# A change to a kernel

A Trainium2 kernel in Tile for eight cores. Each change is traced through the code before it is run; then its result is given, and at the end why.

## The inputs

From the reference program:

~~~python
D_MODEL = 1024
BATCH = 1
SEQ = 1024
DEPTH = 1
D_MIX = D_MODEL
D_SSM = D_MIX // 2
D_CONV = D_MIX - D_SSM
SSM_GROUP = 16
N_SSM_GROUPS = D_SSM // SSM_GROUP
SSM_STATE = 64
CONV_HEADS = 8
CONV_WIDTH = 3
D_FF = ((8 * D_MODEL // 3 + 127) // 128) * 128
FFN_CONV_WIDTH = 3
N_MOD = 6
D_IN_PROJ = D_SSM + 3 * D_CONV
EPS = 1e-6
DT_MIN = 1e-3
DT_MAX = 1e-1
LAMBDA_RE_MAX = -1e-4
kernel_name = 'hymba_s5_shortconv_convffn_adaln'
_first_inputs = setup_float32
~~~

The reference program's inputs, by name, type and shape, before any split over the cores:

~~~text
x: bfloat16 [1, 1024, 1024]
c: bfloat16 [1, 1024]
w_ada: bfloat16 [1, 1024, 6144]
b_ada: bfloat16 [1, 6144]
g_pre_mix: bfloat16 [1, 1024]
g_post_mix: bfloat16 [1, 1024]
w_in: bfloat16 [1, 1024, 2048]
ssm_lam_re: bfloat16 [1, 32, 64]
ssm_lam_im: bfloat16 [1, 32, 64]
ssm_log_step: bfloat16 [1, 32]
ssm_b_re: bfloat16 [1, 32, 64, 16]
ssm_b_im: bfloat16 [1, 32, 64, 16]
ssm_c_re: bfloat16 [1, 32, 16, 64]
ssm_c_im: bfloat16 [1, 32, 16, 64]
ssm_d: bfloat16 [1, 512]
glu_w: bfloat16 [1, 512, 512]
glu_b: bfloat16 [1, 512]
g_out_ssm: bfloat16 [1, 512]
conv_w: bfloat16 [1, 3, 512]
g_out_conv: bfloat16 [1, 512]
w_out: bfloat16 [1, 1024, 1024]
g_pre_ffn: bfloat16 [1, 1024]
g_post_ffn: bfloat16 [1, 1024]
w_up: bfloat16 [1, 1024, 5632]
ffn_conv_w: bfloat16 [1, 3, 5632]
w_down: bfloat16 [1, 2816, 1024]
~~~

## The kernel

This version passes the check below. Parts that the changes do not touch are left out, as marked.

~~~python
import math
from concourse import bass, mybir
ALL = ("core_a", "core_b", "hbm")
def input_shard_spec():
    return {
        "ssm_lam_re": (None, ALL, None),
        "ssm_lam_im": (None, ALL, None),
        "ssm_log_step": (None, ALL),
        "ssm_b_re": (None, ALL, None, None),
        "ssm_b_im": (None, ALL, None, None),
        "ssm_c_re": (None, ALL, None, None),
        "ssm_c_im": (None, ALL, None, None),
# ... lines 13 to 16 left out
def kernel(tc, ins, outs):
    nc = tc.nc
    bf = mybir.dt.bfloat16
    f32 = mybir.dt.float32
    i32 = mybir.dt.int32
    A = mybir.ActivationFunctionType
    O = mybir.AluOpType
    V, S, G, PE, SP = nc.vector, nc.scalar, nc.gpsimd, nc.tensor, nc.sync
    EPS = 1e-6
    NB, NC = 2, 64
# ... lines 27 to 34 left out
    ):
# ... lines 36 to 39 left out
        def big():
            return psa.tile([128, 512], f32, name="bigps")
        def warm(n):
            wps = psd.tile([128, 512], f32, name="dps")
            for _ in range(n):
                PE.matmul(wps[:], wrm[:, 0:128], wrm[:], start=True, stop=True)
        def mid(dt=f32, cols=512):
            return psb.tile([128, cols], dt, name="midps")
        mod1 = cst.tile([128, 8, 2], f32, name="mod1")
        mod2 = cst.tile([128, 8, 4], f32, name="mod2")
        xnT = [cst.tile([128, 8, 8, NC], bf, name=f"xnT{b}") for b in range(NB)]
        yT = [cst.tile([128, 8, NC], bf, name=f"yT{b}") for b in range(NB)]
        h2a = [cst.tile([128, 8, 8, NC], bf, name=f"h2a{b}") for b in range(NB)]
        quarter = lambda ts: [ts[q // 2][:].rearrange("p r k c -> p (r k c)")[:, 2048 * (q % 2) : 2048 * (q % 2) + 2048].rearrange("p (r c) -> p r c", r=8) for q in range(4)]
# ... lines 54 to 67 stand in the diff
        SP.dma_start(out=xa[:].unsqueeze(1), in_=ins["x"][0].rearrange("(i r) c -> i r c", r=8)[:, bass.ds(pid, 1), :])
        wav = ins["w_ada"][0].rearrange("(k p) n -> p k n", p=128)
        wada1 = early.tile([128, 8, 256], bf, name="wada1")
        for k in range(0, 8, 4):
            SP.dma_start(out=wada1[:, k : k + 4, :], in_=wav[:, k : k + 4, bass.ds(pid * 256, 256)])
        win = early.tile([128, 8, 4, 64], bf, name="win")
        wiv = ins["w_in"][0].rearrange("(k p) (q n) -> p k q n", p=128, q=4)
        vt = cst.tile([56, 128], bf, name="vt")
        SP.dma_start(out=vt[0:48, :], in_=ins["b_ada"][0].rearrange("(k p) -> k p", p=128))
        SP.dma_start(out=vt[48:56, :], in_=ins["g_pre_mix"][0].rearrange("(k p) -> k p", p=128))
        dcol = cst.tile([128, 1], bf, name="dcol")
        cwb = cst.tile([128, 3], bf, name="cwb")
        SP.dma_start(out=cwb[64:128, :], in_=ins["conv_w"][0].rearrange("t p -> p t"))
        for q in range(4):
            SP.dma_start(out=win[:, :, q, :], in_=wiv[:, :, q, bass.ds(pid * 64, 64)])
# ... lines 83 to 90 stand in the diff
        for g in range(2):
            SP.dma_start(out=dcol[64 * g : 64 * g + 64, :], in_=ins["ssm_d"][0].rearrange("(p o) -> p o", o=1))
        glub = cst.tile([1, 512], bf, name="glub")
        SP.dma_start(out=glub[:], in_=ins["glu_b"][0:1, :])
        gob = early.tile([40, 8, 128], bf, name="gob")
        for h, n in enumerate(["ssm", "conv"]):
            SP.dma_start(out=gob[:, :, 64 * h : 64 * h + 64], in_=ins["g_out_" + n][0:1, :].rearrange("o (r p) -> o r p", p=64).broadcast_to([40, 8, 64]))
        fv = cst.tile([64, 128], bf, name="fv")
        G.memset(fv[:], 0.0)
# ... lines 100 to 116 left out
        def load_wo(h, op):
            after(SP.dma_start(out=wo[64 * h : 64 * h + 64, :, :], in_=ins["w_out"][0, 512 * h : 512 * h + 512, :].rearrange("(r p) n -> p r n", p=64)), op)
        def load_ffn(op):
            wuv = ins["w_up"][0].rearrange("(k p) (q n) -> p k q n", p=128, q=2)
            for q in range(2):
                after(SP.dma_start(out=wu[:, :, q, :], in_=wuv[:, :, q, bass.ds(pid * 352, 352)]), op)
            after(SP.dma_start(out=wd[:, 0:2, :], in_=ins["w_down"][0, 0:256, :].rearrange("(k p) n -> p k n", p=128)), op)
            after(SP.dma_start(out=wd[0:96, 2, :], in_=ins["w_down"][0, 256:352, :]), op)
# ... lines 125 to 130 left out
        Wpt = early.tile([128, 2, 1216], bf, name="Wp")
# ... lines 132 to 136 left out
        Wp, Cp = blocks(Wpt), blocks(Cpt)
        Wd, Cd = diag(Wpt), diag(Cpt)
        idf = cst.tile([128, 128], f32, name="idf")
        G.memset(idf[:], 0.0)
        G.affine_select(out=idf[:], in_=idf[:], compare_op=O.not_equal, fill=1.0, base=0, pattern=[[-1, 128]], channel_multiplier=1)
        idb = cst.tile([128, 128], bf, name="idb")
        V.tensor_copy(idb[:], idf[:])
        wrm = early.tile([128, 512], bf, name="wrm")
        G.memset(wrm[:], 0.0)
        mhalf = cst.tile([128, 1], f32, name="mhalf")
        G.memset(mhalf[:], -0.5)
        NE, NCH = 9, NB * NC
# ... lines 149 to 158 left out
        epsc = cst.tile([128, 1], f32, name="epsc")
# ... lines 160 to 166 left out
        selr = early.tile([128, 8, 40], bf, name="selr")
        G.memset(selr[:], 0.0)
        self_ = cst.tile([128, 5], f32, name="self")
        V.tensor_reduce(out=self_[:, 0:4], in_=idf[:, 0:64].rearrange("p (j h) -> p j h", h=16), axis=mybir.AxisListType.X, op=O.add)
        V.tensor_reduce(out=self_[:, 4:5], in_=idf[:, 64:128], axis=mybir.AxisListType.X, op=O.add)
        for r in range(8):
            V.tensor_scalar_mul(selr[:, r, 5 * r : 5 * r + 5], self_[:], 1.0 / 64)
        pair = cst.tile([128, 128], f32, name="pair")
        with tc.collective(
            replica_groups=[list(range(8))],
            shared_outs=[t[:] for t in [mod1, mod2, *xnT, *yT, *h2a]],
            sems=2 + 3 * NB + 8,
        ) as cc:
            sem_m1, sem_m2 = cc.sems[0:2]
# ... lines 181 to 190 stand in the diff
            S.activation(xn[:], xa[:], A.Square, accum_out=ss[:])
            pf = cst.tile([128, 3, 2], f32, name="pf")
# ... lines 193 to 198 stand in the diff
            PE.transpose(cps0[:, 0:8], vt0[:], idb[0:8, 0:8])
            ctan = cst.tile([128, 8], f32, name="ctan")
            S.activation(ctan[:], cps0[:, 0:8], A.Tanh, scale=0.5)
            zr = cst.tile([128, 2], f32, name="zr")
            zi = cst.tile([128, 2], f32, name="zi")
            V.scalar_tensor_tensor(out=zi[:], in0=li, scalar=1.0 / TWO_PI, in1=stp[:], op0=O.mult, op1=O.mult)
# ... lines 205 to 208 left out
            V.scalar_tensor_tensor(out=csb[:], in0=ctan[:], scalar=1.0, in1=chalf[:], op0=O.add, op1=O.mult)
            mag = cst.tile([128, 2, NE], f32, name="mag")
            for q in range(2):
                V.tensor_scalar_mul(mag[:, q, :], itf[:, 0:NE], zr[:, q : q + 1])
# ... lines 213 to 221 stand in the diff
                    PE.matmul(mps[:, i : i + 1], wada1[:, k, 128 * i : 128 * i + 128], csb[:, k : k + 1], start=k == 0, stop=k == 7)
            modo = cst.tile([128, 6], f32, name="modo")
            S.copy(modo[:, 0:2], mps[:, 0:2])
# ... lines 225 to 230 left out
            for h in range(2):
                V.tensor_scalar_mul(xn[:, 512 * h : 512 * h + 512], xa[:, 512 * h : 512 * h + 512], rs[:])
            xo = early.tile([128, NB, 8, NC], bf, name="xo")
            xps = psa.tile([128, 8, 128], bf, name="bigps")
            for k in range(8):
                PE.transpose(xps[:, k, :], xn[:, 128 * k : 128 * k + 128], idb[:])
            wrap(anp[:].rearrange("p a q n -> p (a q n)"), 4 * NE, "b")
            trp = cst.tile([128, 2, 2, NE], f32, name="trp")
            S.activation(trp[:], anp[:], A.Sin, scale=SIN)
            V.tensor_copy(xo[:, 0, :, :], xps[:, :, 0:NC])
            S.copy(xo[:, 1, :, :], xps[:, :, NC : 2 * NC])
            inc = cc.remote_dma_broadcast_einops(xnT[0][:], xo[:, 0, :, :], remote_sem=sem_x[0], repeat="R p k c -> S p R k c")
# ... lines 243 to 248 stand in the diff
            S.copy(vc[:, 0:56], vps[:, 0:56])
            cw = cst.tile([128, 3], f32, name="cw")
            S.copy(cw[64:128, :], cwb[64:128, :])
            ang = early.tile([128, 2, 2, NCH], f32, name="ang")
# ... lines 253 to 261 stand in the diff
            tq = cst.tile([128, 8, 2], f32, name="tq")
            nr, den, fr, fi, u1, u2, u3, u4 = (tq[:, i, :] for i in range(8))
            ni = pw[:, 1, :, 7]
# ... lines 265 to 270 left out
            V.reciprocal(den, den)
# ... lines 272 to 293 left out
            bt1 = cst.tile([128, 2, 16], f32, name="bt1")
            bt2 = cst.tile([128, 2, 16], f32, name="bt2")
            def bc16(t):
                return t.unsqueeze(2).broadcast_to([128, 2, 16])
            bt3 = cst.tile([128, 2, 16], f32, name="bt3")
            bt4 = cst.tile([128, 2, 16], f32, name="bt4")
            V.tensor_mul(bt1[:], bnat[:, 0, :, :], bc16(fr))
# ... lines 301 to 303 left out
            V.tensor_sub(bb[:, 0, :, :], bt1[:], bt2[:])
            V.tensor_add(bb[:, 1, :, :], bt3[:], bt4[:])
            def outer(pws, n, vec):
                return (
                    pws.unsqueeze(3).broadcast_to([128, 2, n, 16]),
                    vec.unsqueeze(2).broadcast_to([128, 2, n, 16]),
                )
# ... lines 311 to 317 stand in the diff
                    P = slice(64 * gp, 64 * gp + 64)
                    (eng.tensor_sub if ri == 0 else eng.tensor_add)(Wd[P, ri, :, 0:8, 16 * gp : 16 * gp + 16], o1[P], o2[P])
            def in_bias():
                bps = mid()
                for t in range(2):
                    for k in range(8):
                        PE.matmul(bps[:, t : t + 1], win[:, k, 2 * t : 2 * t + 2, :].rearrange("p q n -> p (q n)"), sh1[:, k : k + 1], start=k == 0, stop=k == 7)
                bcol = cst.tile([128, 2], f32, name="bcol")
                return bcol, S.copy(bcol[:], bps[:, 0:2])
            def in_proj_a(b):
                pA = big()
                for k in range(8):
                    PE.matmul(pA[:], wi2[:, k, 0:128], xnT[b][:, :, k, :], start=k == 0, stop=k == 7)
                return pA
            def in_proj_b(b, pB=None, ks=range(8)):
                pB = pB or big()
# ... lines 334 to 347 stand in the diff
                if eng is V:
                    V.tensor_scalar_add(us[0:64, :, :], pAv[0:64, 0::2, :], bcol[0:64, 0:1])
                else:
                    S.activation(us[0:64, :, :], pAv[0:64, 0::2, :], A.Identity, bias=bcol[0:64, 0:1])
                S.activation(us[64:128, :, :], pAv[0:64, 1::2, :], A.Identity, bias=bcol[0:64, 0:1])
                return us
            def mixer_vec(b, pA, pB):
                cg = wk.tile([128, 512], bf, name="cg")
                S.activation(cg[64:128, :], pB[0:64, :], A.Identity, bias=bcol[0:64, 1:2])
                bg = wk.tile([128, 512], bf, name="bg")
                S.activation(bg[64:128, :], pA[64:128, :], A.Identity, bias=bcol[64:128, 0:1])
                return cg, bg
            def mixer_x(us):
                xp = mid()
                X = xp[:, 0:256].rearrange("p (q r c) -> p q r c", q=2, r=2)
                for q in range(2):
                    for ri in range(2):
                        for i in range(4):
                            PE.matmul(X[:, q, ri, :], BT[:, q, ri, i, :], us[:, i, :], start=i == 0, stop=i == 3)
                return X
            def mixer_scan(b, X):
# ... lines 369 to 377 left out
                for q in range(2):
                    for ri in range(2):
                        V.tensor_tensor_scan(Q[:, q, ri, 1 + NC * b : 1 + NC * b + NC], r8[:, q, :], t1[:, q, ri, :], Q[:, q, ri, NC * b : NC * b + 1], O.mult, O.add)
                yield
                Qb = Q[:, :, :, 1 + NC * b : 1 + NC * b + NC]
                t3 = w1.tile([128, 2, 2, NC], f32, name="t3")
                t4 = w1.tile([128, 2, 2, NC], f32, name="t4")
# ... lines 385 to 387 left out
                yield V.tensor_add(Sb[:, :, :, 1 + NC * b : 1 + NC * b + NC], t3[:], t4[:])
            def mixer_taps(us):
                yp = mid()
                Y = yp[:, 0:256].rearrange("p (j c) -> p j c", j=4)
                return Y
            def mixer_y(b, us, Y):
# ... lines 394 to 400 stand in the diff
            def mixer_p2(b, pB, cg):
                t0 = 512 * b
                return V.scalar_tensor_tensor(out=P2[64:128, 2 + t0 : 514 + t0], in0=pB[64:128, :], scalar=bcol[64:128, 1:2], in1=cg[64:128, :], op0=O.add, op1=O.mult)
            def mixer_conv(b):
                t0 = 512 * b
                cv = big()
                for t in range(3):
                    PE.matmul(cv[:].rearrange("p (s c) -> p s c", s=8), dgc[64:128, t, :], P2[64:128, t0 + t : t0 + t + 512].rearrange("p (c s) -> p s c", s=8), start=t == 0, stop=t == 2)
                return cv
            def mixer_out(b, Y, bg, cv):
                ysb = wk.tile([128, 8, NC], bf, name="ysb")
                S.activation(ysb[0:64, 0::2, :], Y[0:64, :, :], A.Gelu_apprx_tanh)
                S.activation(ysb[0:64, 1::2, :], Y[64:128, :, :], A.Gelu_apprx_tanh)
                prod = V.tensor_mul(ysb[64:128, :, :], bg[64:128, :].rearrange("p (s c) -> p s c", s=8), cv[64:128, :].rearrange("p (s c) -> p s c", s=8))
                inc = cc.remote_dma_broadcast_einops(yT[b][:], ysb[:], remote_sem=sem_y[b], rearrange="R p S c -> S p R c")
                cc.wait_inc(sem_y[b], inc, acquire=[yT[b][:]])
                return prod
            a1 = cst.tile([128, 8], f32, name="a1")
            s2 = cst.tile([128, 8], f32, name="s2")
# ... lines 420 to 426 stand in the diff
                S.copy(vc[:, 56:80], vps2[:, 0:24])
                mq = mid()
                for i in range(4):
                    for k in range(8):
                        PE.matmul(mq[:, i : i + 1], wada2[:, k, 128 * i : 128 * i + 128], csb[:, k : k + 1], start=k == 0, stop=k == 7)
                S.copy(modo[:, 2:6], mq[:, 0:4])
                inc = cc.remote_dma_broadcast_einops(mod2[:], modo[:, 2:6], remote_sem=sem_m2, repeat="R p f -> S p R f")
                cc.wait_inc(sem_m2, inc, acquire=[mod2[:]])
            def modulation2_use():
                V.tensor_add(mod[:, 16:48], mod2[:].rearrange("p r i -> p (r i)"), vc[:, 16:48])
                V.tensor_mul(a1[:], mod[:, 16:24], vc[:, 56:64])
                V.scalar_tensor_tensor(out=s2[:], in0=mod[:, 32:40], scalar=1.0, in1=vc[:, 64:72], op0=O.add, op1=O.mult)
                V.tensor_mul(a2[:], mod[:, 40:48], vc[:, 72:80])
# ... lines 440 to 446 stand in the diff
                for n in range(8):
                    PE.matmul(mp[:, 0:NC], onesm[:], sq[:, n, :], start=n == 0, stop=n == 7)
                rf = wk.tile([128, NC], f32, name="rf" + tag)
                S.activation(rf[:], mp[:, 0:NC], A.Sqrt, bias=epsc[:])
                r = wk.tile([128, NC], bf, name="r" + tag)
                with nc.allow_low_precision("row scale of a bf16 tensor"):
                    V.reciprocal(r[:], rf[:])
                return r
            def token_mix(b):
                y = yT[b]
                gp_ = mid()
                gate = gp_[:, 0:256].rearrange("p (m c) -> p m c", m=4)
                yg = wk.tile([128, 8, NC], bf, name="yg")
# ... lines 460 to 500 left out
                t = wk.tile([128, 8, NC], bf, name="to")
# ... lines 502 to 518 left out
                yield "rms 2"
                x1l = w1.tile([128, 2, 2, 4, 32], bf, name="x1l")
                for u in range(2):
                    G.tensor_copy(x1l[:, u], x1[:, :, 32 * u : 32 * u + 32].rearrange("p (q i) c -> p i q c", i=2))
                rp = mid()
                for u in range(2):
                    for i in range(2):
                        PE.matmul(rp[:, 256 * u + 128 * i : 256 * u + 128 * i + 128], x1l[:, u, i, :, :].rearrange("p q c -> p (q c)"), idb[:], start=True, stop=True)
                x1r[b] = wk.tile([128, 512], f32, name="x1r")
                S.copy(x1r[b][:], rp[:])
                yield "residual"
            pA0 = in_proj_a(0)
# ... lines 531 to 538 stand in the diff
                P = slice(64 * gp, 64 * gp + 64)
# ... lines 540 to 553 stand in the diff
                V.tensor_mul(p1[:], *outer(pw[:, 0], NE, (csel if ri == 0 else ncsel)[:, ri]))
                G.tensor_mul(p2[:], *outer(pw[:, 1], NE, csel[:, 1 - ri]))
# ... lines 556 to 573 stand in the diff
            next(scan0)
            lps = mid()
            for d in range(4):
                for par in range(2):
                    s0 = 7 - 2 * d - par if par else 7 - 2 * d
                    n = 0
                    for q in range(2):
# ... lines 581 to 642 stand in the diff
            till(1, "head scale")
            warm(2)
            till(0, "rms 1")
            till(1, "head spread")
            ups = mid()
            for q in range(2):
                for m in range(3):
                    w = 128 if m < 2 else 96
                    for k in range(8):
                        PE.matmul(ups[0:w, 3 * q + m : 3 * q + m + 1], wu[:, k, q, 128 * m : 128 * m + w], sh2b[:, k : k + 1], start=k == 0, stop=k == 7)
            ub = cst.tile([128, 6], f32, name="ub")
            uv, pv = (t.rearrange("p (q m) -> p q m", q=2) for t in (ub[:], ups[:, 0:6]))
            S.copy(uv[:, :, 0:2], pv[:, :, 0:2])
# ... lines 656 to 674 left out
            hs = late.tile([128, 6, 2 + 512 * NB], bf, name="hs")
            V.memset(hs[:, :, 0:2], 0.0)
            gt = [late.tile([128, 3, 512], bf, name=f"gt{b}") for b in range(NB)]
            ds = [late.tile([128, 4, 1024], bf, name=f"ds{b}") for b in range(NB)]
            cvs = {}
            ups_ = {}
            def ffn_mm(b, m, q):
                t0 = 512 * b
                w = 128 if m < 2 else 96
                up = big()
# ... lines 685 to 711 stand in the diff
                for i in range(2):
                    if k0 == 0:
                        dn[q, nh, i] = psd.tile([128, 512], f32, name="dps") if i else mid()
                    m = 2 * u + i
                    for k in range(k0, k1):
                        w = 128 if k < 2 else 96
                        PE.matmul(dn[q, nh, i][:], gt[b][0:w, k, 128 * m : 128 * m + 128], wd[0:w, k, 512 * nh : 512 * nh + 512], start=k == 0, stop=k == 2)
            incs = [0] * 4
            def down_send(q, nh):
# ... lines 721 to 727 stand in the diff
                    cc.wait_inc(sem_r[q], incs[q], acquire=[ys[q]])
            def down(q):
                for nh in range(2):
                    down_mm(q, nh, 0, 3)
                    down_send(q, nh)
            def total(q):
                sp = big()[:, 0:256]
                for r in range(8):
                    PE.matmul(sp, idb[:], ys[q][:, r, :], start=r == 0, stop=r == 7)
                return sp
            fs = {}
            def finish_a(q):
                sp = total(q)
# ... lines 741 to 747 stand in the diff
                b, u = divmod(q, 2)
                acc, t = fs.pop(q)
# ... lines 750 to 770 stand in the diff
            till(0, "residual")
            ffn_up(0, 1, 0)
            ffn_up(0, 2, 1)
            ffn_act(0, 1)
            till(1, "residual")
            ffn_up(0, 2, 0)
            A2L = late.tile([128, 2, 4, 32], f32, name="A2L")
            G.tensor_copy(A2L[:], a2[:].rearrange("p (q i) -> p i q", i=2).unsqueeze(3).broadcast_to([128, 2, 4, 32]))
            aps = mid()
            for i in range(2):
                PE.matmul(aps[:, 128 * i : 128 * i + 128], A2L[:, i, :, :].rearrange("p q c -> p (q c)"), idf[:], start=True, stop=True)
            a2r = cst.tile([128, 256], f32, name="a2r")
            ffn_up(1, 0, 1)
            ffn_act(0, 2)
            S.copy(a2r[:], aps[:, 0:256])
            ffn_up(1, 0, 0)
            down(0)
# ... lines 788 to 812 stand in the diff
~~~

## The check

Each version is built for the chip and then run in the instruction-level simulator with its race detector on. The run must end, and the outputs must be finite and agree with the reference within bounds. A version can fail by a data race, a semaphore race, a deadlock, NaN or inf, wrong values, a read of memory that it has not written, or a refusal by the build. The simulator fills memory that was never written with NaN and refuses most reads of bytes that still belong to an earlier tile. Tile gives a tile its slot at its first write; tiles of one tag take their slots in the order in which the code first writes them, while other ready work may be reordered; a deadlock over slots is found when the kernel is built.

## Change 1, to the kernel above

~~~diff
--- before.py
+++ after.py
@@ -54,14 +54,14 @@
         ys, fin = quarter(xnT), quarter(h2a)
         def act_load(out, in_):
             return S.dma_start(out=out, in_=in_)
+        vt0 = cst.tile([8, 128], bf, name="vt0")
+        act_load(vt0[:], ins["c"][0].rearrange("(k p) -> k p", p=128))
         prm = cst.tile([128, 3, 2], bf, name="prm")
         lsv = ins["ssm_log_step"][0:1, :].rearrange("o (q g) -> o g q", g=2)
         for g in range(2):
             act_load(prm[64 * g : 64 * g + 64, 2, :], lsv[:, g, :].broadcast_to([64, 2]))
         act_load(prm[:, 1, :], ins["ssm_lam_im"][0].rearrange("(q g) p -> (g p) q", g=2))
         act_load(prm[:, 0, :], ins["ssm_lam_re"][0].rearrange("(q g) p -> (g p) q", g=2))
-        vt0 = cst.tile([8, 128], bf, name="vt0")
-        act_load(vt0[:], ins["c"][0].rearrange("(k p) -> k p", p=128))
         bnat = cst.tile([128, 2, 2, 16], bf, name="bnat")
         cnat = cst.tile([64, 2, 2, 64], bf, name="cnat")
         xa = cst.tile([128, 1024], bf, name="xa")
@@ -83,8 +83,7 @@
         for r, n in enumerate(["re", "im"]):
             SP.dma_start(out=bnat[:, r, :, :], in_=ins["ssm_b_" + n][0].rearrange("(q g) p h -> (g p) q h", g=2))
         for r, n in enumerate(["re", "im"]):
-            for u in range(2):
-                SP.dma_start(out=cnat[:, r, u, :], in_=ins["ssm_c_" + n][0].rearrange("g h p -> (g h) p"))
+            SP.dma_start(out=cnat[:, r, :, :], in_= ins["ssm_c_" + n][0].rearrange("g h p -> (g h) p").unsqueeze(1).broadcast_to([64, 2, 64]))
         vt2 = cst.tile([24, 128], bf, name="vt2")
         for i, n in enumerate(["g_post_mix", "g_pre_ffn", "g_post_ffn"]):
             SP.dma_start(out=vt2[8 * i : 8 * i + 8, :], in_=ins[n][0].rearrange("(k p) -> k p", p=128))
@@ -181,10 +180,10 @@
             sem_x, sem_y, sem_h = (cc.sems[2 + NB * i : 2 + NB * i + NB] for i in range(3))
             sem_r, sem_f = cc.sems[8:12], cc.sems[12:16]
             TWO_PI = 2 * math.pi
-            def wrap(t, n, tag):
+            def wrap(t, n, tag, eng=V):
                 k = early.tile([128, n], i32, name="wrk" + tag)
-                V.tensor_copy(k[:], t)
-                V.tensor_sub(t, t, k[:])
+                eng.tensor_copy(k[:], t)
+                eng.tensor_sub(t, t, k[:])
             SIN = 2 * math.pi * (1 - 1e-6)
             xn = early.tile([128, 1024], bf, name="xn")
             ss = cst.tile([128, 1], f32, name="ss")
@@ -193,6 +192,9 @@
             stp = cst.tile([128, 2], f32, name="stp")
             V.tensor_copy(pf[:], prm[:])
             S.activation(stp[:], pf[:, 2, :], A.Exp)
+            V.tensor_scalar(out=ss[:], in0=ss[:], scalar1=1.0 / 1024, scalar2=EPS, op0=O.mult, op1=O.add)
+            rs = cst.tile([128, 1], f32, name="rs")
+            G.tensor_tensor(rs[:], ss[:], mhalf[:], op=O.pow)
             lr, li = pf[:, 0, :], pf[:, 1, :]
             V.tensor_scalar_min(lr, lr, -1e-4)
             cps0 = mid(bf, 128)
@@ -213,9 +215,6 @@
             mg = cst.tile([128, 2, NE], f32, name="mg")
             S.activation(mg[:], mag[:], A.Exp)
             wrap(zi[:], 2, "a")
-            V.tensor_scalar(out=ss[:], in0=ss[:], scalar1=1.0 / 1024, scalar2=EPS, op0=O.mult, op1=O.add)
-            rs = cst.tile([128, 1], f32, name="rs")
-            G.tensor_tensor(rs[:], ss[:], mhalf[:], op=O.pow)
             mps = mid()
             for i in range(2):
                 for k in range(8):
@@ -243,6 +242,7 @@
             cc.wait_inc(sem_x[0], inc, acquire=[xnT[0][:]])
             inc = cc.remote_dma_broadcast_einops(xnT[1][:], xo[:, 1, :, :], remote_sem=sem_x[1], repeat="R p k c -> S p R k c")
             cc.wait_inc(sem_x[1], inc, acquire=[xnT[1][:]])
+            junk = cst.tile([128, 1], f32, name="junk")
             vps = mid(bf, 128)
             PE.transpose(vps[:, 0:56], vt[:], idb[0:56, 0:56])
             vc = cst.tile([128, 80], f32, name="vc")
@@ -253,9 +253,9 @@
             for q in range(2):
                 G.tensor_scalar_mul(ang[:, 0, q, :], itf[:, NE:], zi[:, q : q + 1])
             G.tensor_scalar_add(ang[:, 1, :, :], ang[:, 0, :, :], 0.25)
-            dgc = cst.tile([128, 3, 128], bf, name="dgc")
-            for t in range(3):
-                G.tensor_scalar_mul(dgc[64:128, t, :], idf[64:128, :], cw[64:128, t : t + 1])
+            wrap(ang[:].rearrange("p a q n -> p (a q n)"), 4 * NCH, "c", G)
+            r8 = cst.tile([128, 2, NC], f32, name="r8")
+            G.tensor_copy(r8[:], mg[:, :, 0:1].broadcast_to([128, 2, NC]))
             pw = cst.tile([128, 2, 2, NE], f32, name="pw")
             V.tensor_mul(pw[:, 0, :, :], trp[:, 1, :, :], mg[:])
             V.tensor_mul(pw[:, 1, :, :], trp[:, 0, :, :], mg[:])
@@ -311,7 +311,7 @@
             for ri in range(2):
                 o1 = early.tile([128, 2, 8, 16], f32, name=f"o1{ri}")
                 o2 = early.tile([128, 2, 8, 16], f32, name=f"o2{ri}")
-                eng = G if ri else V
+                eng = V
                 eng.tensor_mul(o1[:], *outer(pw[:, 0, :, 1:9], 8, bb[:, ri]))
                 eng.tensor_mul(o2[:], *outer(pw[:, 1, :, 1:9], 8, bb[:, 1 - ri]))
                 for gp in range(2):
@@ -334,14 +334,25 @@
                 for k in ks:
                     PE.matmul(pB[:].rearrange("p (c r) -> p c r", r=8), wi2[:, k, 128:256], xnT[b][:, :, k, :].rearrange("p r c -> p c r"), start=k == 0, stop=k == 7)
                 return pB
-            warm(7)
+            xr = cst.tile([128, NB, 8, NC], bf, name="xr")
+            xps2 = psd.tile([128, 8, 128], bf, name="dps")
+            for k in range(8):
+                PE.transpose(xps2[:, k, :], xa[:, 128 * k : 128 * k + 128], idb[:])
+            gps = psd.tile([128, 8, 128], bf, name="dps")
+            for r in range(8):
+                PE.transpose(gps[0:40, r, :], selr[:, r, :], idb[:])
+            wps = mid()
+            for _ in range(4):
+                PE.matmul(wps[:], wrm[:, 0:128], wrm[:], start=True, stop=True)
             bcol, gate_op = in_bias()
+            for b in range(NB):
+                S.copy(xr[:, b, :, :], xps2[:, :, NC * b : NC * b + NC])
+            Gsel = cst.tile([40, 8, 128], bf, name="Gsel")
+            S.copy(Gsel[:], gps[0:40, :, :])
             load_wada2(gate_op)
             load_gw(gate_op)
             load_wo(0, gate_op)
             load_fv()
-            r8 = cst.tile([128, 2, NC], f32, name="r8")
-            G.tensor_copy(r8[:], mg[:, :, 0:1].broadcast_to([128, 2, NC]))
             def mixer_u(b, pA, eng):
                 us = wk.tile([128, 4, NC], bf, name="us")
                 pAv = pA[:].rearrange("p (s c) -> p s c", s=8)
@@ -394,7 +405,7 @@
                 cs = slice(NC * b, NC * b + NC)
                 for j in range(4):
                     for i in range(j + 1):
-                        PE.matmul(Y[:, j, :], LK[:, j - i, :], us[:, i, :], start=i == 0, stop=False)
+                        PE.matmul(Y[:, j, :], LK(j - i), us[:, i, :], start=i == 0, stop=False)
                     for q in range(2):
                         for ri in range(2):
                             PE.matmul(Y[:, j, :], Cp[:, q, ri, 1 + 2 * j : 3 + 2 * j, :].rearrange("p s n -> p (s n)"), Sb[:, q, ri, cs], start=False, stop=q == 1 and ri == 1)
@@ -420,7 +431,6 @@
             a2 = cst.tile([128, 8], f32, name="a2")
             sh2b = cst.tile([128, 8], bf, name="sh2b")
             yg_op = [None]
-            junk = cst.tile([128, 1], f32, name="junk")
             def modulation2():
                 vps2 = mid(bf, 128)
                 PE.transpose(vps2[:, 0:24], vt2[:], idb[0:24, 0:24])
@@ -440,7 +450,6 @@
                 V.tensor_copy(sh2b[:], mod[:, 24:32])
             bcn = lambda t: t.unsqueeze(2).broadcast_to([128, 8, NC])
             bct = lambda t: t.unsqueeze(1).broadcast_to([128, 8, NC])
-            xr = cst.tile([128, NB, 8, NC], bf, name="xr")
             x1r = [None, None]
             def inv_rms(sq, tag):
                 mp = mid()
@@ -531,8 +540,17 @@
             cps = mid(bf, 128)
             for r in range(2):
                 PE.transpose(cps[:, 64 * r : 64 * r + 64], cnat[:, r, :, :].rearrange("a u p -> a (u p)"), idb[0:64, 0:64])
-            pB0 = in_proj_b(0)
-            us0 = mixer_u(0, pA0, S)
+            BT = cst.tile([128, 2, 2, 4, 128], bf, name="BT")
+            def bt(ri):
+                ps = psb.tile([128, 2, 4, 128], bf, name="midps")
+                for q in range(2):
+                    for i in range(4):
+                        PE.transpose(ps[:, q, i, :], Wp[:, q, ri, 2 * i : 2 * i + 2, :].rearrange("p s n -> p (s n)"), idb[:])
+                return ps
+            bt0 = bt(0)
+            pB0 = in_proj_b(0, None, range(2))
+            bt1 = bt(1)
+            in_proj_b(0, pB0, range(2, 6))
             csel = cst.tile([128, 2, 2, 16], f32, name="csel")
             ncsel = cst.tile([128, 2, 2, 16], f32, name="ncsel")
             for gp in range(2):
@@ -540,14 +558,7 @@
                 for r in range(2):
                     S.copy(csel[P, r, :, :], cps[P, 64 * r : 64 * r + 64].rearrange("p (q g h) -> p q g h", q=2, g=2)[:, :, gp, :])
             S.mul(ncsel[:], csel[:], -1.0)
-            BT = cst.tile([128, 2, 2, 4, 128], bf, name="BT")
-            bps2 = [None, None]
-            for ri in range(2):
-                bps2[ri] = psb.tile([128, 2, 4, 128], bf, name="midps")
-                for q in range(2):
-                    for i in range(4):
-                        PE.transpose(bps2[ri][:, q, i, :], Wp[:, q, ri, 2 * i : 2 * i + 2, :].rearrange("p s n -> p (s n)"), idb[:])
-            wrap(ang[:].rearrange("p a q n -> p (a q n)"), 4 * NCH, "c")
+            us0 = mixer_u(0, pA0, S)
             for ri in range(2):
                 p1 = early.tile([128, 2, NE, 16], f32, name=f"p1{ri}")
                 p2 = early.tile([128, 2, NE, 16], f32, name=f"p2{ri}")
@@ -556,18 +567,28 @@
                 for gp in range(2):
                     P = slice(64 * gp, 64 * gp + 64)
                     G.tensor_sub(Cd[P, ri, :, ::-1, 16 * gp : 16 * gp + 16], p1[P], p2[P])
-            S.copy(BT[:, :, 0, :, :], bps2[0][:])
-            V.tensor_copy(BT[:, :, 1, :, :], bps2[1][:])
+            V.tensor_copy(BT[:, :, 1, :, :], bt1[:])
+            S.copy(BT[:, :, 0, :, :], bt0[:])
             trg = cst.tile([128, 2, 2, NCH], f32, name="trg")
             S.activation(trg[:], ang[:], A.Sin, scale=SIN)
             nsin = cst.tile([128, 2, NCH], f32, name="nsin")
             S.mul(nsin[:], trg[:, 0, :, :], -1.0)
+            S.activation(junk[:], epsc[:], A.Gelu_apprx_tanh)
             psin = trg[:, 0, :, :]
             pcos = trg[:, 1, :, :]
+            dgc = cst.tile([128, 3, 128], bf, name="dgc")
+            for t in range(3):
+                G.tensor_scalar_mul(dgc[64:128, t, :], idf[64:128, :], cw[64:128, t : t + 1])
+            for h in range(2):
+                c = slice(64 * h, 64 * h + 64)
+                G.tensor_scalar_mul(gob[:, :, c], gob[:, :, c], (32.0, 64.0)[h])
+            G.tensor_mul(Gsel[:], Gsel[:], gob[:])
+            X0 = mixer_x(us0)
+            in_proj_b(0, pB0, range(6, 8))
             cg0, bg0 = mixer_vec(0, pA0, pB0)
-            X0 = mixer_x(us0)
             pA1 = in_proj_a(1)
-            us1 = mixer_u(1, pA1, S)
+            dcf = cst.tile([128, 1], f32, name="dcf")
+            V.tensor_copy(dcf[:], dcol[:])
             scan0 = mixer_scan(0, X0)
             next(scan0)
             next(scan0)
@@ -581,62 +602,46 @@
                         for ri in range(2):
                             PE.matmul(lps[:, 128 * d + 64 * par : 128 * d + 64 * par + 64], Wp[:, q, ri, s0 : s0 + 2, :].rearrange("p s n -> p (s n)"), Cp[:, q, ri, 0, :], start=n == 0, stop=n == 3)
                             n += 1
-            LK = cst.tile([128, 4, 128], bf, name="LK")
-            S.copy(LK[:, 1:4, :].rearrange("p a b -> p (a b)"), lps[:, 128:512])
-            dcf = cst.tile([128, 1], f32, name="dcf")
-            V.tensor_copy(dcf[:], dcol[:])
-            V.scalar_tensor_tensor(out=LK[:, 0, :], in0=idf[:], scalar=dcf[:], in1=lps[:, 0:128], op0=O.mult, op1=O.add)
-            S.activation(junk[:], epsc[:], A.Gelu_apprx_tanh)
+            LK0 = cst.tile([128, 128], bf, name="LK0")
+            LK1 = cst.tile([128, 3, 128], bf, name="LK1")
+            LK = lambda d: LK1[:, d - 1, :] if d else LK0[:]
+            S.copy(LK1[:].rearrange("p a b -> p (a b)"), lps[:, 128:512])
+            V.scalar_tensor_tensor(out=LK0[:], in0=idf[:], scalar=dcf[:], in1=lps[:, 0:128], op0=O.mult, op1=O.add)
+            us1 = mixer_u(1, pA1, S)
             mixer_p2(0, pB0, cg0)
+            Y0 = mixer_taps(us0)
+            mixer_y(0, us0, Y0)
+            cv0 = mixer_conv(0)
+            load_wo(1, mixer_out(0, Y0, bg0, cv0))
             X1 = mixer_x(us1)
             scan1 = mixer_scan(1, X1)
             next(scan1)
-            pB1 = in_proj_b(1, None, range(4))
-            Y0 = mixer_taps(us0)
-            mixer_y(0, us0, Y0)
-            cv0 = mixer_conv(0)
-            in_proj_b(1, pB1, range(4, 8))
-            load_wo(1, mixer_out(0, Y0, bg0, cv0))
+            pB1 = in_proj_b(1)
             cg1, bg1 = mixer_vec(1, pA1, pB1)
+            next(scan1)
             next(scan1)
             modulation2()
             mixer_p2(1, pB1, cg1)
-            next(scan1)
-            xps2 = psd.tile([128, 8, 128], bf, name="dps")
-            for k in range(8):
-                PE.transpose(xps2[:, k, :], xa[:, 128 * k : 128 * k + 128], idb[:])
-            gps = big()
-            gpt = gps[:].bitcast(bf).rearrange("p (r m) -> p r m", r=8)
-            for r in range(8):
-                PE.transpose(gpt[0:40, r, :], selr[:, r, :], idb[:])
-            cv1 = mixer_conv(1)
-            Y1 = mixer_taps(us1)
-            mixer_y(1, us1, Y1)
-            mixer_out(1, Y1, bg1, cv1)
             tm = [token_mix(0), token_mix(1)]
             def till(b, label):
                 while next(tm[b]) != label:
                     pass
-            Gsel = cst.tile([40, 8, 128], bf, name="Gsel")
-            for h in range(2):
-                c = slice(64 * h, 64 * h + 64)
-                V.scalar_tensor_tensor(out=Gsel[:, :, c], in0=gpt[0:40, :, c], scalar=(32.0, 64.0)[h], in1=gob[:, :, c], op0=O.mult, op1=O.mult)
-            for b in range(NB):
-                S.copy(xr[:, b, :, :], xps2[:, :, NC * b : NC * b + NC])
             till(0, "gate b")
-            warm(4)
-            till(1, "gate a")
+            Y1 = mixer_taps(us1)
+            mixer_y(1, us1, Y1)
+            cv1 = mixer_conv(1)
             till(0, "head sums")
-            load_ffn(yg_op[0])
+            load_ffn(mixer_out(1, Y1, bg1, cv1))
             S.activation(junk[:], epsc[:], A.Sqrt)
+            warm(5)
             till(0, "head scale")
             S.activation(junk[:], epsc[:], A.Tanh)
+            till(0, "head spread")
+            till(1, "gate a")
             till(1, "gate b")
-            till(0, "head spread")
             S.activation(junk[:], epsc[:], A.Sqrt)
             modulation2_use()
             till(0, "head norm")
-            warm(2)
             till(0, "w_out")
             till(1, "head sums")
             till(0, "square 1")
@@ -685,27 +690,36 @@
                 for k in range(8):
                     PE.matmul(up[0:w, :].rearrange("p (c r) -> p c r", r=8), wu[:, k, q, 128 * m : 128 * m + w], h2a[b][:, :, k, :].rearrange("p r c -> p c r"), start=k == 0, stop=k == 7)
                 ups_[b, m, q] = up
-            def ffn_conv(b, m, q):
+            def ffn_conv(b, m, q, lo=0, hi=512):
                 t0 = 512 * b
                 w = 128 if m < 2 else 96
-                up = ups_.pop((b, m, q))
                 i = 3 * q + m
                 hv = hs[0:w, i, :]
-                S.activation(hv[:, 2 + t0 : 514 + t0], up[0:w, :], A.Identity, bias=ub[0:w, i : i + 1])
+                n = slice(lo, hi)
+                at = lambda d: hv[:, t0 + lo + d : t0 + hi + d]
+                S.activation(at(2), ups_[b, m, q][0:w, n], A.Identity, bias=ub[0:w, i : i + 1])
                 f = lambda j: fw[0:w, 3 * i + j : 3 * i + j + 1]
-                c0 = wk.tile([128, 512], bf, name=f"c0{q}")
-                V.tensor_scalar_mul(c0[0:w, :], hv[:, 2 + t0 : 514 + t0], f(2))
-                V.scalar_tensor_tensor(out=c0[0:w, :], in0=hv[:, 1 + t0 : 513 + t0], scalar=f(1), in1=c0[0:w, :], op0=O.mult, op1=O.add)
-                V.scalar_tensor_tensor(out=c0[0:w, :], in0=hv[:, t0 : 512 + t0], scalar=f(0), in1=c0[0:w, :], op0=O.mult, op1=O.add)
-                cvs[b, m, q] = c0
+                if lo == 0:
+                    cvs[b, m, q] = wk.tile([128, 512], bf, name=f"c0{q}")
+                c0 = cvs[b, m, q]
+                V.tensor_scalar_mul(c0[0:w, n], at(2), f(2))
+                V.scalar_tensor_tensor(out=c0[0:w, n], in0=at(1), scalar=f(1), in1=c0[0:w, n], op0=O.mult, op1=O.add)
+                V.scalar_tensor_tensor(out=c0[0:w, n], in0=at(0), scalar=f(0), in1=c0[0:w, n], op0=O.mult, op1=O.add)
             def ffn_up(b, m, q):
                 ffn_mm(b, m, q)
                 ffn_conv(b, m, q)
             def ffn_act(b, m):
+                ffn_silu(b, m)
+                ffn_glu(b, m)
+            def ffn_silu(b, m):
                 w = 128 if m < 2 else 96
-                sa = wk.tile([128, 512], bf, name="sa")
-                S.activation(sa[0:w, :], cvs[b, m, 0][0:w, :], A.Silu)
-                V.tensor_mul(gt[b][0:w, m, :], sa[0:w, :], cvs[b, m, 1][0:w, :])
+                sas[b, m] = wk.tile([128, 512], bf, name="sa")
+                S.activation(sas[b, m][0:w, :], cvs[b, m, 0][0:w, :], A.Silu)
+            def ffn_glu(b, m, lo=0, hi=512):
+                w = 128 if m < 2 else 96
+                n = slice(lo, hi)
+                V.tensor_mul(gt[b][0:w, m, n], sas[b, m][0:w, n], cvs[b, m, 1][0:w, n])
+            sas = {}
             dn = {}
             def down_mm(q, nh, k0, k1):
                 b, u = divmod(q, 2)
@@ -721,7 +735,7 @@
                 b, u = divmod(q, 2)
                 for i in range(2):
                     dst = ds[b][:, 2 * u + i, 512 * nh : 512 * nh + 512]
-                    S.copy(dst, dn[q, nh, i][:])
+                    (V.tensor_copy if q == 3 and i else S.copy)(dst, dn[q, nh, i][:])
                 for h in range(2 * nh, 2 * nh + 2):
                     incs[q] += cc.remote_dma_broadcast_einops(ys[q][32 * h : 32 * h + 32, :, :], ds[b][:, 2 * u : 2 * u + 2, 256 * h : 256 * h + 256], remote_sem=sem_r[q], rearrange="R (j S) m c -> S (m j) R c", sizes={"S": 8})
                 if nh:
@@ -741,7 +755,7 @@
                 sqf = w1.tile([128, 256], bf, name="sqf")
                 acc = wk.tile([128, 1], f32, name="acc")
                 S.activation(sqf[:], sp, A.Square, accum_out=acc[:])
-                t = w1.tile([128, 256], f32, name="tf")
+                t = wk.tile([128, 256], f32, name="tf")
                 V.tensor_mul(t[:], sp, a2r[:])
                 fs[q] = acc, t
             def finish_b(q):
@@ -750,21 +764,28 @@
                 mp = mid()
                 PE.matmul(mp[:, 0:1], pair[:], acc[:], start=True, stop=True)
                 mr = wk.tile([128, 1], f32, name="mr")
-                V.tensor_scalar_add(mr[:], mp[:, 0:1], EPS)
+                if q < 2:
+                    V.tensor_scalar_add(mr[:], mp[:, 0:1], EPS)
+                else:
+                    S.activation(mr[:], mp[:, 0:1], A.Sqrt, bias=epsc[:])
                 r = wk.tile([128, 1], f32, name="rf")
-                G.tensor_tensor(r[:], mr[:], mhalf[:], op=O.pow)
+                if q < 2:
+                    G.tensor_tensor(r[:], mr[:], mhalf[:], op=O.pow)
+                else:
+                    V.reciprocal(r[:], mr[:])
+                yield
                 ob = wk.tile([128, 256], bf, name="ob")
                 V.scalar_tensor_tensor(out=ob[:], in0=t[:], scalar=r[:], in1=x1r[b][:, 256 * u : 256 * u + 256], op0=O.mult, op1=O.add)
                 inc = cc.remote_dma_broadcast_einops(fin[q], ob[:], remote_sem=sem_f[q], repeat="R p c -> S p R c")
                 cc.wait_inc(sem_f[q], inc, acquire=[fin[q]])
                 ov = outs[0][0].rearrange("(q i r) (h c) -> q h i r c", q=4, r=8, h=4)
-                for h in range(4):
-                    (SP if h % 2 or q < 3 else S).dma_start(out=ov[q, h], in_=fin[q][32 * h : 32 * h + 32, :, :])
+                for h in range(2):
+                    (SP if h or q < 3 else S).dma_start(out=ov[q, 2 * h : 2 * h + 2], in_=fin[q][64 * h : 64 * h + 64, :, :])
             ffn_mm(0, 0, 1)
+            ffn_mm(0, 0, 0)
+            ffn_conv(0, 0, 1)
             till(1, "rms 2")
-            ffn_mm(0, 0, 0)
             S.activation(junk[:], epsc[:], A.Silu)
-            ffn_conv(0, 0, 1)
             ffn_conv(0, 0, 0)
             ffn_up(0, 1, 1)
             ffn_act(0, 0)
@@ -788,25 +809,35 @@
             ffn_up(1, 1, 1)
             ffn_act(1, 0)
             down(1)
-            ffn_up(1, 1, 0)
             finish_a(0)
-            ffn_up(1, 2, 1)
+            ffn_mm(1, 1, 0)
+            f0, f1 = finish_b(0), finish_b(1)
+            next(f0)
+            ffn_conv(1, 1, 0)
+            finish_a(1)
+            next(f0, None)
+            ffn_mm(1, 2, 0)
+            next(f1)
+            ffn_conv(1, 2, 0)
             ffn_act(1, 1)
-            finish_b(0)
-            ffn_up(1, 2, 0)
+            next(f1, None)
+            ffn_mm(1, 2, 1)
+            ffn_conv(1, 2, 1, 0, 256)
+            ffn_silu(1, 2)
+            ffn_conv(1, 2, 1, 256, 512)
+            ffn_glu(1, 2, 0, 256)
+            ffn_glu(1, 2, 256, 512)
             down_mm(2, 0, 0, 2)
             down_mm(2, 1, 0, 2)
-            ffn_act(1, 2)
-            finish_a(1)
+            S.activation(junk[:], epsc[:], A.Sqrt)
             down_mm(2, 0, 2, 3)
             down_send(2, 0)
             down_mm(2, 1, 2, 3)
             down_send(2, 1)
-            finish_b(1)
             down(3)
             finish_a(2)
-            finish_b(2)
+            list(finish_b(2))
             finish_a(3)
-            finish_b(3)
+            list(finish_b(3))
             late_cm.__exit__(None, None, None)
         order.__exit__(None, None, None)
~~~

### Trace

1. Hunks in order.
 - `vt0` is loaded ahead of `prm`.
 - `cnat` takes one broadcast DMA per `r` instead of two copies.
 - `wrap` gets `eng`; `rs`, `junk` and `r8` move up; the `ang` wrap moves up onto `G`; `dgc` moves down.
 - The `o1/o2` products all go to `V`.
 - `xps2` and `gps` become `dps` tiles transposed early, with four filler matmuls in a `midps` tile; `xr` and `Gsel` are filled early by `S`.
 - `LK` becomes a lambda over `LK0` and `LK1`. `bps2` becomes `bt0`/`bt1`, interleaved with `in_proj_b(0, ...)`.
 - The mixer for b=0 is finished ahead of X1; Y1, cv1 and `mixer_out(1, ...)` move into the token stages; `load_ffn` hangs on the latter.
 - `ffn_conv` and `ffn_glu` take column ranges; `tf` moves to `wk`; `finish_b` becomes a generator; q≥2 uses Sqrt and reciprocal; output goes out in two DMAs per q; the tail is reordered.

2. `cnat`: the destination `cnat[:, r, :, :]` is [64,2,64]. The source `(g h) p` is [64,64], then unsqueezed and broadcast to [64,2,64]. Both u halves receive the same rows as before. A repeated source is legal for a DMA by the Trainium skill's DMA page; only a repeated destination is warned against.

3. Early scalars. `ss` is produced by the Square with `accum_out=ss[:]`, ahead of the moved `V.tensor_scalar`, then `G` raises it with `mhalf`, which `G.memset` filled. `rs` is still written before `V.tensor_scalar_mul(xn..., rs[:])`. `r8` reads `mg[:, :, 0:1]`, written by `S.activation(mg[:], mag[:], A.Exp)` above it. `junk` exists before its first activation.

4. `wrap(ang..., G)`: does `G` see a complete `ang`? Both halves are written by `G.tensor_scalar_mul` and `G.tensor_scalar_add` just before, and Tile orders them. Operands are SBUF, f32 and i32, so the bar on GpSimd touching PSUM is not met. Whether the f32 to i32 cast on `G` rounds as on `V` decides whether the angle stays in half a turn; the Trainium skill does not say. This stays as a small risk.

5. `xps2`, `gps`: each is 8·128·2 = 2048 bytes, one bank. If `psd` had one slot, `gps` would wait for the `xr` copies, which stand behind `S.copy(bcol[:], ...)`, and that needs PE work written after `gps`. The pool lines are left out. The unchanged `down_mm(2, 0, 0, 2)` then `down_mm(2, 1, 0, 2)` tests this: both open a `dps` tile, and the first only ends in `down_send(2, 0)`, after `down_mm(2, 0, 2, 3)`. So either there are two slots, or PE work may overtake a blocked write. Either way `gps` proceeds.

6. `Gsel`: `S.copy(Gsel[:], gps[0:40, :, :])` reads only the 40 transposed partitions. `gob` is then scaled by 32 or 64, exact powers of two, and multiplied in. The product matches the old fused one, and it exists before `till(0, "head spread")`.

7. `bt`: is the `bt1` name reused harmfully? The older [128,2,16] tile feeds `tensor_sub` into `bb`, which is traced earlier; the rebinding follows. First `midps` writes run `cps, bt0, bt1, X0, lps, Y0, X1`. `cps` ends at the `csel` copies; X0 needs BT, so `bt0` and `bt1` are evacuated by the time `lps` wants a slot. pB0 covers k = 0–1, 2–5, 6–7: start at 0, stop at 7, once each. The other work between goes to other tiles, and two live tiles never share a bank, so the accumulation bits of pB0 survive.

8. `LK(0)` is `LK0`; `LK(3)` is `LK1[:, 2, :]`, from `lps` columns 384..511. Both are written before `mixer_y(0, ...)`. scan0 is advanced three times before `lps`; scan1 once, then twice, the same three as before. `dgc` is written before `mixer_conv(0)`. `mixer_p2(0)` fills P2 columns 2..513, and conv 0 reads at most column 513.

9. Big tiles: pA0 ends at us0 and bg0, pB0 at cg0 and `mixer_p2(0)`; cv0 and pB1 follow those readers. No reader of an older tile waits on a later one.

10. Exchanges stay in the order y0, m2, y1. `till(0, "gate b")` now precedes `mixer_out(1, ...)`; the printed head of `token_mix(0)` takes `yT[0]`, already acquired by `cc.wait_inc(sem_y[b], ...)`. `till(1, "gate a")` stands after the wait for y1. The interior of `token_mix` is left out.

11. Reuse of `xnT` as `ys` and `h2a` as `fin`: could the earlier `finish_b(0)` overwrite a peer's live `h2a[0]`? It needs ys[0] from every core through `sem_r[0]`. Those follow each core's `down(0)`, which reads all of `gt[0]`, made after every `ffn_mm(0, ...)`. The same holds for q=1. Closed by the data chain.

12. `ffn_conv(1, 2, 1, 0, 256)`: t0=512, `at(2)` writes columns 514..769 and `at(0)` reads 512..767; 512 and 513 come from b=0. The second range writes 770..1025 and reads from 768 on, already written. The two `ffn_glu` halves cover 0..511. `sas` is bound before any call. `c00` holds (1,1,0) and (1,2,0) together; `wk` has at least two slots, since both `x1r` tiles live to the end.

13. `finish_b`: next(f0), `finish_a(1)`, next(f0, None). Two `tf` and two `acc` tiles are live, hence the move to `wk`, which step 12 gives two slots. Each generator yields once; `list(...)` drains the last two. For q≥2, Sqrt with `bias=epsc[:]` then `V.reciprocal` gives the same power −½, `epsc` being the bias `inv_rms` already uses. Its fill is left out.

14. Output DMA: `ov[q, 2 * h : 2 * h + 2]` is [2,32,8,256], the source [64,8,256]. Both have 131072 elements, and source partition 64h+32u+i meets head 2h+u, row i, in stream order. Does an unequal rank get refused? Every other printed plain DMA matches shapes, and `xa[:].unsqueeze(1)` does so deliberately; the Trainium skill does not state a shape test. The DMA page's warning on SBUF dims stepping whole partitions would bite only if the SBUF side were split as (2,32); as written it keeps partitions in dim 0. This is the chief remaining risk, of kind H.

15. `V.tensor_copy if q == 3 and i` reads a PSUM bank and writes bf16 SBUF, legal for VectorE. Each `ds` block is written before its broadcast.

16. Weighing: no certain fault appears. The first doubt by time is the unequal-rank output DMA, at build; next the rounding of the `G` cast. The riskiest new accesses to shared memory, the early `fin` broadcasts, are closed by step 11. The forecast is that the version passes.

Verdict before the run: it passes the check (chance of passing: 66 in 100).

### Result

The version passed the check.

## Why change 1 passed

A near version deadlocked:

~~~text
concourse.bass_interp.DeadlockException: Deadlock detected!
Tile tf_1470 (needed by I-1471, InstTensorTensor from kernel.py::748) is waiting for a slot of tag 'tf' (without tag= or offset=, a tile's tag is its name) of pool 'w1' (bufs=1); all of that tag's slots are held by tf_1436.
If the tiles on a line above must be live at the same time, raise bufs= for their tag or give some of them another tag.
Core 0, ins I-1473, InstTensorScalarPtr from kernel.py::767 deadlocked waiting for instruction I-1471, InstTensorTensor from kernel.py::748 to start in instruction I-1473
[cut]
~~~

From that version to this one (the hunks that bear on the fault; 10 others are left out):

~~~diff
--- before.py
+++ after.py
@@ -745,5 +756,5 @@
                 acc = wk.tile([128, 1], f32, name="acc")
                 S.activation(sqf[:], sp, A.Square, accum_out=acc[:])
-                t = w1.tile([128, 256], f32, name="tf")
+                t = wk.tile([128, 256], f32, name="tf")
                 V.tensor_mul(t[:], sp, a2r[:])
                 fs[q] = acc, t
@@ -806,13 +817,17 @@
             finish_a(1)
             next(f0, None)
-            ffn_mm(1, 2, 1)
+            ffn_mm(1, 2, 0)
             next(f1)
-            ffn_conv(1, 2, 1)
+            ffn_conv(1, 2, 0)
             ffn_act(1, 1)
             next(f1, None)
-            ffn_up(1, 2, 0)
+            ffn_mm(1, 2, 1)
+            ffn_conv(1, 2, 1, 0, 256)
+            ffn_silu(1, 2)
+            ffn_conv(1, 2, 1, 256, 512)
+            ffn_glu(1, 2, 0, 256)
+            ffn_glu(1, 2, 256, 512)
             down_mm(2, 0, 0, 2)
             down_mm(2, 1, 0, 2)
-            ffn_act(1, 2)
             S.activation(junk[:], epsc[:], A.Sqrt)
             down_mm(2, 0, 2, 3)
~~~

The easiest break is in the tail. `finish_a(0)` writes a `tf` tile, `next(f0)` stops at `yield`, `finish_a(1)` writes the next `tf`, and only `next(f0, None)` issues the multiply-add into `ob` that reads the first. Two `tf` tiles must therefore be live. What keeps this right is `t = wk.tile([128, 256], f32, name="tf")`.

The near version had the same order with the tile in `w1`, and its message gives `w1` as `bufs=1`. There `tf_1470`, needed by `V.tensor_mul(t[:], sp, a2r[:])` (I-1471), waits for the slot held by `tf_1436`. I-1473, at the line of that `ob` multiply-add, is the reader that would free `tf_1436`, and it waits for I-1471 to start. Both are VectorE instructions, and `tc.manual_schedule()` keeps each engine's instructions in the written order, so the cycle closes.

The rule comes from the message and the slot rule: tiles live together need separate slots. The size of `wk` is not printed, but `x1r[0]` and `x1r[1]`, one tag in `wk`, are both live when `finish_b(0)` and `finish_b(1)` read `x1r[0]`, so it has at least two slots.

The trace in hindsight. The forecast was right. Step 13 decided it, resting on step 12's slot inference.

Step 9, "No reader of an older tile waits on a later one": `bg1` reads `pA1` behind `cg1`, which reads `pB1`; `pB1` can use the slot `cv0` frees.
Step 11, "reads all of `gt[0]`": `down(0)` reads columns 0 to 255 of three blocks; all six `ffn_mm(0, ...)` still precede it.
Step 12, "both `x1r` tiles live to the end": `x1r[0]` is last read in `finish_b(1)`.
Step 13, "two `acc` tiles are live": the pair matmul in `next(f0)` reads the first `acc` before `finish_a(1)`.

The pass settles step 14's unequal ranks for this build and step 4's cast in the simulator; the chip is not run. Steps 5, 10 and 13 leaned on left-out lines.

To carry over. When a helper is split at a `yield` and another instance's first half is issued before its second, count the tiles of each tag that are live across the split and check that their pool has that many slots.
